# A change to a kernel

A Trainium2 kernel in raw Bass. Each change is traced through the code before it is run; then its result is given, and at the end why.

## The inputs

From the reference program:

~~~python
D_MODEL = 1024
BATCH = 1
SEQ = 256
DEPTH = 1
GRID_W = 64
CTX_LEN = 256
A_HEADS = 8
A_HEAD_DIM = 64
D_A = A_HEADS * A_HEAD_DIM
LORA_W = 64
LORA_A = 64
LORA_G = 128
B_HEADS = 8
B_HEAD_DIM = 64
D_B = B_HEADS * B_HEAD_DIM
WIN_H = 8
WIN_W = 16
N_EXPERTS = 16
N_GROUPS = 4
EXPERTS_PER_GROUP = N_EXPERTS // N_GROUPS
TOP_K = 2
D_EXPERT = 512
RMS_EPS = 1e-6
GN_EPS = 64e-5
IN_SPLITS = (D_A, D_A, D_A, 2 * LORA_W, 2 * LORA_A, LORA_G, D_B, D_B, D_B, D_MODEL, D_MODEL)
IN_COLS = sum(IN_SPLITS)
IN_OFFSETS = tuple(int(o) for o in np.cumsum(IN_SPLITS)[:-1])
DEPTH_2 = 2
HEAD_DIM = 64
POOL_WIDTH = D_MODEL // 4
POOL_WINDOWS = (2, 4, 8, 16)
N_POOL_GROUPS = len(POOL_WINDOWS)
POOL_GC = POOL_WIDTH // N_POOL_GROUPS
ATTN_WIDTH = D_MODEL - POOL_WIDTH
N_ATTN_HEADS = ATTN_WIDTH // HEAD_DIM
DIL_PATTERNS = ((128, 1), (512, 4), (2048, 16))
HEADS_PER_PATTERN = N_ATTN_HEADS // len(DIL_PATTERNS)
ROT_DIM = HEAD_DIM // 4
ROPE_THETA = 500000.0
BLK = 128
PLE_DIM = 256
def setup_inputs(seed=0):
    out = dict(first_inputs(seed))
    for name, value in second_inputs(seed + 1).items():
        if name != "x":
            out[name + "_2"] = value
    return out
def setup_inputs(seed=0):
    import zlib
    import numpy as np
    out = dict(_drawn_inputs(seed))
    spreads = {}
    factors = {'rw_w_lora_b': 5.422,
     'rw_k_k': 2.828,
     'rw_k_a': 3.783,
     'rw_ln_g': 3.91,
     'rw_ln_b': 7.392,
     'na_q_g': 8.0,
     'na_k_g': 8.0,
     'na_rpb': 3.584,
     'norm1_2': 5.631,
     'pool_scale_2': 5.9,
     'norm2_2': 8.029,
     'norm3_2': 200.0,
     'final_norm_2': 21.448,
     'p_2': 4.937,
     'w_gate_2': 7.021,
     'w_ple_2': 4.935}
    for name, (base, spread) in spreads.items():
        noise = np.random.default_rng([zlib.crc32(name.encode()), seed]).standard_normal(out[name].shape)
        drawn = base * np.exp(spread * noise) if base else spread * noise
        out[name] = jnp.asarray(drawn.astype(out[name].dtype))
    for name, factor in factors.items():
        out[name] = (out[name] * factor).astype(out[name].dtype)
    return out
~~~

## The kernel

This version passes the check below. Parts that the changes do not touch are left out, as marked.

~~~python
from contextlib import ExitStack
import itertools
import concourse.bass as bass
from concourse import mybir
F32 = mybir.dt.float32
F32R = mybir.dt.float32r
I32 = mybir.dt.int32
ALU = mybir.AluOpType
ACT = mybir.ActivationFunctionType
AX = mybir.AxisListType.X
P = 128
KB = 1024
def two_block_kernel(nc, a, out):
# ... lines 14 to 66 left out
    psum = ctx.enter_context(nc.psum_tensor("psum", [P, 8, 512], F32))
# ... lines 68 to 1647 left out
    gact = [Region(free_off + 51 * KB + 512, 8 * KB).take("gact0", [P, KT, 2, P], F32R),
# ... lines 1649 to 2032 left out
                n = P * (t + 1)
                pool.affine_select(out=m, in_=m, compare_op=ALU.is_ge, fill=NEG, base=P * t,
                                   pattern=[[-1, n]], channel_multiplier=1)
                pool.drain()
                pool.affine_select(out=m, in_=m, compare_op=ALU.is_ge, fill=NEG,
                                   base=STEPS_BACK * DIL[g] - P * t, pattern=[[1, n]], channel_multiplier=-1)
                pool.drain()
        pool.drain().then_inc(C["done"], 1)
    def counts_vector(dve):
        dve.wait_ge(C["iota"], 1)
        for g, w in enumerate(WINS):
            dve.tensor_scalar(cnt[:, g, :], cnt[:, g, :], float(w), None, ALU.min)
        dve.drain()
        dve.reciprocal(cnt[:, :, :], cnt[:, :, :])
    def masks_vector(dve):
        for g in range(3):
            dve.drain()
            dve.tensor_scalar(dand[:, :], dint[:, :], DIL[g] - 1, None, ALU.bitwise_and)
            dve.drain()
            dve.tensor_scalar(cmask[:, g, :], dand[:, :], 0, None, ALU.is_equal)
            dve.drain()
            dve.tensor_scalar(cmask[:, g, :], cmask[:, g, :], -NEG, NEG, ALU.mult, ALU.add)
        dve.drain().then_inc(C["vec"], 1)
    def angles_vector(dve):
        dve.wait_ge(C["pos_in"], 32)
        dve.tensor_copy(posf[:, :], posi[:, :])
        dve.drain()
        for t in range(NT):
            dve.tensor_scalar(ang[:, t, :], invf[:, :], posf[:, t:t + 1], None, ALU.mult)
        dve.drain()
        dve.tensor_scalar(kint[:, :, :], ang[:, :, :], 0.15915494309189535, None, ALU.mult)
        dve.drain()
        dve.tensor_copy(kflt[:, :, :], kint[:, :, :])
        dve.drain()
        af = ang[:, :, :].rearrange("p t r -> p (t r)")
        kf = kflt[:, :, :].rearrange("p t r -> p (t r)")
        for part in (6.28125, 0.0019350051879882812, 3.019915981956753e-07):
            dve.scalar_tensor_tensor(out=af, in0=kf, scalar=-part, in1=af, op0=ALU.mult, op1=ALU.add)
            dve.drain()
        dve.tensor_scalar(af, af, 3.1415925, -3.1415925, ALU.min, ALU.max)
        dve.drain().then_inc(C["ang"], 1)
    def cosines_vector(dve):
        dve.wait_ge(C["sin"], 1)
        dve.tensor_tensor(cs_t[:, 0, :, :], cs_t[:, 0, :, :], cs_t[:, 0, :, :], ALU.mult)
        dve.drain()
        dve.tensor_scalar(cs_t[:, 0, :, :], cs_t[:, 0, :, :], -2.0, 1.0, ALU.mult, ALU.add)
    def const2_scalar(act):
        act.wait_ge(C["ang"], 1)
        act.activation(cs_t[:, 0, :, :], ang[:, :, :], ACT.Sin, scale=0.5)
        act.activation(cs_t[:, 1, :, :], ang[:, :, :], ACT.Sin)
        act.drain().then_inc(C["sin"], 1)
    NLIST = E - 4
    TOPK = 2
    def n_w1(i):
        return NM + 3 * i - 1 if i > 1 else NM + 3 * i
    def n_w3(i):
        return NM + 3 * i + 1
    def n_w2(i):
        return NM + 2 if i == 0 else NM + 3 * i + (3 if i < E - 1 else 2)
    H0 = n_w1(1)
    LIST_PLACES = (3, 4, 5, 6, 14, 7, 8, 9, 10, 11, 12, 13)
    GROUPS = ((1,), (2,), (3,), (4, 5), (6, 7), (8, 9), (10, 11, 12))
    def group_of(i):
        return next(g for g, steps in enumerate(GROUPS) if i in steps)
    def column_of(i):
        return sum(slots_of(x) for x in GROUPS[group_of(i)] if x < i)
    def columns_of(g):
        return sum(slots_of(x) for x in GROUPS[g])
    def next_group(i):
        if listed(i) and i == GROUPS[group_of(i)][-1] and group_of(i) + 2 < len(GROUPS):
            return group_of(i) + 2
        return None
    def listed(i):
        return 1 <= i <= NLIST
    def place(i):
        return LIST_PLACES[i - 1] if listed(i) else E - 1 - i
    def slots_of(i):
        return slots_at(place(i))
    def row_of(i):
        return sum(slots_of(x) for x in range(1, i))
# ... lines 2113 to 2119 stand in the diff
        for h in range(2):
            if h == 0 and n - NSLOT >= H0:
                sp.wait_ge(X["fdone"], since("fdone", n - NSLOT - H0 + 1))
            else:
                sp.wait_ge(s_wdone, n - NSLOT + 1)
            ks = slice(k // 2 * h, k // 2 * (h + 1))
            sp.dma_start(dst[:, ks, :], src[:, ks, :]).then_inc(s_raw[n % NSLOT] if h else x_raw[n % NSLOT], 16)
    def high_half(act, n, h):
        if h == 0:
            act.wait_ge(x_raw[n % NSLOT], x_raw0[n % NSLOT] + 16 * ((n - H0) // NSLOT + 1))
        else:
            act.wait_ge(s_raw[n % NSLOT], 16 * (n // NSLOT + 1))
        ps = part(h, 2, 4096)
        act.activation(WH[n % NSLOT][:, ps], RAW[n % NSLOT][:, ps], ACT.Copy).then_inc(s_wh if h else X["fwh"], 1)
    def low_half(dve, n, h):
        if h == 0:
            dve.wait_ge(X["fwh"], since("fwh", n - H0 + 1))
        else:
            dve.wait_ge(s_wh, n + 1)
        ps = part(h, 2, 4096)
        dve.tensor_tensor(WL[n % NSLOT][:, ps], RAW[n % NSLOT][:, ps], WH[n % NSLOT][:, ps].bitcast(F32),
                          ALU.subtract).then_inc(s_wl if h else X["fwl"], 1)
    def both_high(act, n):
        high_half(act, n, 0)
        high_half(act, n, 1)
    def both_low(dve, n):
        low_half(dve, n, 0)
        low_half(dve, n, 1)
    def half_here(pe, n, h):
        if n < H0 or h == 1:
            pe.wait_ge(s_wl, n + 1)
        else:
            pe.wait_ge(X["fwl"], since("fwl", n - H0 + 1))
    def moe_sync(sp):
        def fixed(name):
            return a[name][0][0].rearrange("(k p) n -> p k n", p=P)
        def chosen(name, e):
            return a[name][0][bass.ds(e, 1)].rearrange("o (k p) n -> p (o k) n", p=P)
        load_panel(sp, n_w1(0), fixed("moe_w1"))
        load_panel(sp, n_w3(0), fixed("moe_w3"))
        load_panel(sp, n_w2(0), fixed("moe_w2"))
        sp.wait_ge(X["idx"], since("idx", 1))
        before = None
        for i in range(1, E):
            j = place(i)
            e = sp.value_load(idxi[0:1, j:j + 1], min_val=0, max_val=E - 1)
            load_halves(sp, n_w1(i), chosen("moe_w1", e))
            if i > 1:
                load_halves(sp, n_w2(i - 1), chosen("moe_w2", before))
            load_halves(sp, n_w3(i), chosen("moe_w3", e))
            before = e
        load_halves(sp, n_w2(E - 1), chosen("moe_w2", before))
    def list_pool(pool, g):
        if g >= 2:
            pool.wait_ge(X["gat"], since("gat", 4 * (g - 1)))
        for i in GROUPS[g]:
            j, c = place(i), column_of(i)
            n = P - c if i == GROUPS[g][-1] else slots_of(i)
            for t in range(NT):
                ins = pool.tensor_scalar(pickd[g % 2][:, t, c:c + n], slot1[:, 0:n], slotk[:, t, j:j + 1], None,
                                         ALU.is_equal)
        ins.then_inc(X["G"], 1)
    def lists_pool(pool):
        pool.memset(startp[:, :], 0.0)
        pool.drain()
        for i in range(1, NLIST + 1):
            pool.memset(startp[:, place(i):place(i) + 1], float(row_of(i) - row_of(NLIST + 1)))
        pool.wait_ge(s_h, NU_T // 2 + 2)
        pool.drain()
        pool.memset(ybuf[0][0:1, :], 0.0).then_inc(X["zero"], 1)
        pool.wait_ge(X["zero"], since("zero", 1))
        pool.dma_start(yrows[row_of(NLIST + 1):row_of(NLIST + 1) + 1, :], ybuf[0][0:1, :]).then_inc(X["zrow"], 16)
        pool.wait_ge(X["slots"], since("slots", 1))
        for g in range(3):
            list_pool(pool, g)
        for i in range(1, NLIST + 1):
            if i == 1:
                list_pool(pool, 3)
            elif next_group(i - 1) is not None and next_group(i - 1) + 2 < len(GROUPS):
                list_pool(pool, next_group(i - 1) + 2)
            n = slots_of(i)
            pool.wait_ge(X["acc"], since("acc", i + 1))
            pool.dma_start(yrows[row_of(i):row_of(i) + n, :], ybuf[i % 2][0:n, :]).then_inc(x_out[i % 2], 16)
        pool.wait_ge(X["rows"], since("rows", 1))
        pool.wait_ge(X["gat"], since("gat", 4 * len(GROUPS)))
        pool.wait_ge(X["zrow"], since("zrow", 16))
        for b in range(2):
            pool.wait_ge(x_out[b], x_out0[b] + 16 * (NLIST // 2))
        for c in range(TOPK * NT):
            pool.indirect_dma_start(out=coll[:, c, :], out_offset=None, in_=yrows[:, :],
                                    in_offset=bass.IndirectOffsetOnAxis(ap=rowi[:, c:c + 1], axis=0)
                                    ).then_inc(X["coll"], 16)
    def tokens_high(act):
        for t in range(NT):
            act.wait_ge(s_h, NU_T // 2 + t + 1)
            act.activation(htH[:, t, :], htok[:, t, :], ACT.Copy).then_inc(X["tH"], 1)
    def tokens_low(dve, t):
        dve.wait_ge(X["tH"], since("tH", t + 1))
        dve.wait_ge(s_hT, NU_T + 4)
        dve.tensor_tensor(htL[:, t, :], htok[:, t, :], htH[:, t, :].bitcast(F32), ALU.subtract).then_inc(X["tL"], 1)
    def gather_banks(g):
        return (6, 7, 0, 1) if g == 0 else (1, 3, 6, 7)
    def gather_tensor(pe, g, b0, b1):
        if b0 == 0:
            pe.wait_ge(X["G"], since("G", g + 1))
            pe.wait_ge(X["tL"], since("tL", NT))
            if g == 1:
                pe.wait_ge(X["acc"], since("acc", 1))
        for b in range(b0, b1):
            for x in range(2):
                k = 2 * b + x
                for w, ht in enumerate((htH, htL)):
                    at = P * (2 * x + w)
                    for t in range(NT):
                        ins = pe.matmul(psum[:, gather_banks(g)[b], at:at + P], ht[:, t, P * k:P * (k + 1)],
                                        pickd[g % 2][:, t, :], start=(t == 0), stop=(t == NT - 1))
            ins.then_inc(X["gat"], 1)
    def gathered(g, b):
        return gact[g % 2][:, 2 * b:2 * b + 2, :, :].rearrange("p k w n -> p (k w) n")[:, :, 0:columns_of(g)]
    def gather_out(g, b):
        return psum[:, gather_banks(g)[b], :].rearrange("p (q n) -> p q n", n=P)[:, :, 0:columns_of(g)]
    def gather_scalar(act, g, b):
        act.wait_ge(X["gat"], since("gat", 4 * g + b + 1))
        act.activation(gathered(g, b), gather_out(g, b), ACT.Copy).then_inc(X["gaA"], 1)
    def gather_vector(dve, g, b):
        dve.wait_ge(X["gat"], since("gat", 4 * g + b + 1))
# ... lines 2246 to 2252 stand in the diff
    def panel_of(n, k):
        return tuple(w[n % NSLOT][:, :].rearrange("p (k n) -> p k n", k=k) for w in (WH, WL))
    def inner_tensor(pe, i, n, bank, after=None):
        wh, wl = panel_of(n, KT)
        for k in range(KT):
            if k % (KT // 2) == 0:
                half_here(pe, n, k // (KT // 2))
            for t in range(tiles_of(i)):
                aH, aL = rows_of(i, k, t)
                ins = three_pass(pe, psum[0:rows_in(i), bank + t, :], aH, aL, wh[:, k, :], wl[:, k, :], k == 0,
                                 k == KT - 1)
            if k == KT // 2 - 1 and n >= H0:
                ins.then_inc(X["fdone"], 1)
            if k == KT // 2 - 1 and after is not None:
                after(pe)
        ins.then_inc(s_wdone, 1)
    def gate_tensor1(pe, i, after=None):
        if i > 0:
            pe.wait_ge(M["silu"], i)
        if listed(i):
            pe.wait_ge(X["gaA"], since("gaA", 2 * (group_of(i) + 1)))
            pe.wait_ge(X["gaV"], since("gaV", 2 * (group_of(i) + 1)))
        inner_tensor(pe, i, n_w1(i), 0, after=after)
    def scores_tensor(pe):
        pe.wait_ge(M["sig"], 1)
        for t in range(NT):
            i = pe.transpose(psum[:, 6, E * t:E * (t + 1)], scoT[:, P * t:P * (t + 1)], ident[0:E, 0:E])
        i.then_inc(M["scoT"], 1)
    def counts_tensor(pe):
        pe.wait_ge(X["mask"], since("mask", 1))
        for t in range(NT):
            pe.matmul(psum[:, 5, 0:E], ones[:, :], picked[:, t, :], start=(t == 0), stop=(t == NT - 1))
        pe.matmul(psum[:, 5, E:2 * E], earlier[:, :], picked[:, 0, :], start=True, stop=True)
        pe.matmul(psum[:, 5, 2 * E:3 * E], ones[:, :], picked[:, 0, :], start=True, stop=False)
        pe.matmul(psum[:, 5, 2 * E:3 * E], earlier[:, :], picked[:, 1, :], start=False, stop=True
                  ).then_inc(X["cnt"], 1)
    def turn_hidden(pe, i, t, n):
        pe.wait_ge(M["hid"], n)
        for c in range(4):
            m = rows_in(i)
            ins = pe.transpose(psum[:, 2 + t, P * c:P * c + m], hidt[0:m, t, P * c:P * (c + 1)], ident[0:m, 0:m])
        ins.then_inc(X["hT"], 1)
    def turn_tiles(pe, i):
        for t in range(tiles_of(i)):
            turn_hidden(pe, i, t, i + 1)
    def turned(i):
        return NT * i - (max(0, min(i, NLIST + 1) - 1))
    def outer_tensor(pe, i):
        n = n_w2(i)
        wh, wl = panel_of(n, 4)
        pe.wait_ge(M["hL2"], i + 1)
        if i > 0:
            pe.wait_ge(X["acc"], since("acc", i))
        for k in range(4):
            if k % 2 == 0:
                half_here(pe, n, k // 2)
            for t in range(tiles_of(i)):
                ts = slice(P * t, P * t + rows_in(i))
                for half in range(2):
                    hs = slice(PW * half, PW * (half + 1))
                    ins = three_pass(pe, psum[0:rows_in(i), 4 + 2 * t + half, :], hidH[:, k, ts], hidL[:, k, ts], wh[:, k, hs],
                                     wl[:, k, hs], k == 0, k == 3)
            if k == 1 and n >= H0:
                ins.then_inc(X["fdone"], 1)
        ins.then_inc(s_wdone, 1)
    def moe_tensor(pe):
        gate_tensor1(pe, 0, scores_tensor)
        counts_tensor(pe)
        inner_tensor(pe, 0, n_w3(0), 2)
        gather_tensor(pe, 0, 0, 2)
        for t in range(NT):
            turn_hidden(pe, 0, t, 1)
        gather_tensor(pe, 0, 2, 4)
        pe.wait_ge(X["gaA"], since("gaA", 1))
        pe.wait_ge(X["gaV"], since("gaV", 1))
        outer_tensor(pe, 0)
        gate_tensor1(pe, 1)
        gather_tensor(pe, 1, 0, 4)
        for i in range(1, E - 1):
            inner_tensor(pe, i, n_w3(i), 2)
# ... lines 2333 to 2369 left out
    def silu_scalar(act, i):
# ... lines 2371 to 2373 left out
        m, n = rows_in(i), tiles_of(i)
        act.activation(sgt[0:m, 0:n, :], psum[0:m, 0:n, :], ACT.Silu).then_inc(M["silu"], 1)
    def hidden_scalar(act, i):
        for t in range(tiles_of(i)):
            act.wait_ge(X["hT"], since("hT", turned(i) + t + 1))
            m = rows_in(i)
            ins = act.activation(hidH[:, :, P * t:P * t + m], bank3(2 + t)[:, :, 0:m], ACT.Copy)
        ins.then_inc(M["hH2"], 1)
    def rows_scalar(act, i):
# ... lines 2383 to 2387 left out
        m = slots_of(i)
        act.activation(ybuf[i % 2][0:m, :], psum[0:m, 4:6, :].rearrange("p b n -> p (b n)"), ACT.Copy
                       ).then_inc(X["acc"], 1)
    def moe_scalar(act):
# ... lines 2392 to 2402 left out
        for i in range(1, E - 1):
            if listed(i - 1):
# ... lines 2405 to 2422 left out
    def product_vector(dve, i):
        m, n = rows_in(i), tiles_of(i)
# ... lines 2425 to 2427 left out
    def hidden_vector(dve, i):
        dve.wait_ge(M["hH2"], i + 1)
        for t in range(tiles_of(i)):
            ts = slice(P * t, P * t + rows_in(i))
            ins = dve.tensor_tensor(hidL[:, :, ts], bank3(2 + t)[:, :, 0:rows_in(i)], hidH[:, :, ts].bitcast(F32), ALU.subtract)
# ... lines 2433 to 3371 left out
~~~

## The check

Each version is built for the chip and then run in the instruction-level simulator with its race detector on. The run must end, and the outputs must be finite and agree with the reference within bounds. A version can fail by a data race, a semaphore race, a deadlock, NaN or inf, wrong values, a read of memory that it has not written, or a refusal by the build. The simulator fills memory that was never written with NaN and refuses most reads of bytes that still belong to an earlier tile.

## Change 1, to the kernel above

~~~diff
--- before.py
+++ after.py
@@ -2113,7 +2113,7 @@
     def tiles_of(i):
         return 1 if listed(i) else NT
     def rows_in(i):
-        return slots_of(i) if listed(i) else P
+        return slots_of(i) if listed(i) and column_of(i) > 0 else P
     def load_halves(sp, n, src):
         k = src.shape[1]
         dst = RAW[n % NSLOT][:, :].rearrange("p (k n) -> p k n", n=src.shape[2])
@@ -2246,7 +2246,7 @@
         dve.tensor_copy(gathered(g, b), gather_out(g, b)).then_inc(X["gaV"], 1)
     def rows_of(i, k, t):
         if listed(i):
-            tile, c, n = gact[group_of(i) % 2], column_of(i), slots_of(i)
+            tile, c, n = gact[group_of(i) % 2], column_of(i), rows_in(i)
             return tile[:, k, 0, c:c + n], tile[:, k, 1, c:c + n]
         ts = slice(P * t, P * (t + 1))
         return act2H[:, k, ts], act2L[:, k, ts]
~~~

### Trace

1. Hunk one alters `rows_in(i)`: a listed step with `column_of(i) == 0` now gets P = 128 rows, where it had `slots_of(i)`. This touches PSUM banks 0, 2, 3, 4 and 5 through `inner_tensor` and `outer_tensor`, the transposes in `turn_hidden`, and the row or column extents of `sgt`, `hidt`, `hidH` and `hidL`. Hunk two alters `rows_of`: the stationary slice of `gact[group_of(i) % 2]` becomes `c:c + rows_in(i)`. No semaphore line changes.

2. Which steps change? `GROUPS = ((1,), (2,), (3,), (4, 5), (6, 7), (8, 9), (10, 11, 12))`, so column 0 belongs to i = 1, 2, 3, 4, 6, 8 and 10. Steps 5, 7, 9, 11 and 12 keep their own slot counts. For a leader the slice is 0:128, inside the declared `[P, KT, 2, P]`, so nothing leaves the tile.

3. Is 128 legal for the operands? The stationary operand holds up to 128 columns, and the output `psum[0:128, bank + t, :]` covers 128 partitions of one bank. `ident[0:m, 0:m]` becomes the whole identity, and four transposes of 128 columns fill 512 fp32, exactly one bank. `hidH[:, :, P * t:P * t + m]` with t = 0 stays below P. Unlisted steps already use these extents. Legal.

4. Could the wider outputs collide with other work? Listed steps have `tiles_of(i) = 1`, so they use banks 0, 2, 4 and 5, and gathers for g >= 1 use `(1, 3, 6, 7)`. A wider row count adds partitions in the same banks, and the waits `M["silu"]`, `M["hid"]`, `M["hL2"]` and `X["acc"]` still stand before each reuse. The transposed output at bank 2 is unchanged in bank. No new conflict is visible.

5. Are the extra output rows stored? `rows_scalar` keeps `m = slots_of(i)`, and `lists_pool` sends `ybuf[i % 2][0:n, :]` with n = `slots_of(i)`. Extra rows are therefore dropped; only their inputs can do harm.

6. Who writes the 128 columns that a leader now reads? The writes are `act.activation(gathered(g, b), gather_out(g, b), ACT.Copy)` and the matching `dve.tensor_copy`. Both end in `[:, :, 0:columns_of(g)]`. The PE computes all P columns in PSUM, since `list_pool` extends the last member with `n = P - c`, but the copy into SBUF stops at `columns_of(g)`.

7. How large is `columns_of(g)`? The body of `slots_at` is left out. Places appear to rank experts by load: 256 tokens with TOP_K = 2 give 512 assignments, so the expert at place j can hold at most 512 // (j + 1). That bound gives 128, 102, 85, 73, 34, 64, 56, 51, 46, 42, 39 and 36 for steps 1 to 12. Group totals would be 128, 102, 85, 107, 120, 97 and 117, all fitting P, which agrees with the grouping. The exact figures are an inference.

8. First trip, i = 1, group 0, `gact[0]`: 128 columns written and 128 read. It closes on `gathered` with `columns_of(0) = 128`. Its data and waits are `gaA`, `gaV` >= 2 as before.

9. Second trip, i = 2, group 1, `gact[1]`: columns 0..101 are written and 0..127 are read. Group 1 is the first gather into this buffer, so columns 102..127 of every k and both halves have no write under this name. A middle trip, i = 3 in `gact[0]`, reads 85..127 left by group 0, which is stale but written. Step 4 in `gact[1]` reads to 127 with 107 written, again exposing 107..127. The last leader, i = 10 in `gact[0]`, finds group 0's leftovers past 117.

10. Could something fill that tail beforehand? The rest of the `gact` list and the earlier occupants of its bytes are left out. No printed line clears it. If the bytes are fresh, they hold NaN; if an earlier region used them, they still hold that tensor's data. Both are reads outside what was written for this tile. NaN would make psum rows 102..127 NaN, and `turn_hidden` then feeds those rows to a transpose, but the read in `inner_tensor` comes first.

11. Do the waits cover reuse of `gact`? A later gather's copies wait for `X["gat"]`, issued on the PE after the previous user of the buffer, and matmuls complete in program order. The wider read is therefore finished before the overwrite.

12. Ranking: races, bank sharing and operand limits close. The uncovered tail of `gact[1]` at step 2 is met on every schedule, given slots below 128. The remaining doubt is an unseen initial write or tolerated stale bytes whose rows are discarded. The forecast is a refused read of unwritten or foreign bytes.

Verdict before the run: it reads memory that it has not written, or goes out of bounds (chance of passing: 22 in 100).

### Result

The version read memory that it had not written, or went out of bounds.

~~~text
RuntimeError: Attempt to read data for sbuf tensor gact1_274 (id: 231) accessed memory that's potentially conflicting with
  - yacc_203 (line 28, 
~~~

## Trying a fix

Step 9, with step 6, found this: gact1_274 (id 231) is `gact[1]`, whose unwritten tail the wider slice reads. yacc_203, line 28, is likely the earlier holder; the message is cut there. The copies must write all P columns, as `list_pool` already fills them.

~~~diff
--- before.py
+++ after.py
@@ -2236,7 +2236,7 @@
             ins.then_inc(X["gat"], 1)
     def gathered(g, b):
-        return gact[g % 2][:, 2 * b:2 * b + 2, :, :].rearrange("p k w n -> p (k w) n")[:, :, 0:columns_of(g)]
+        return gact[g % 2][:, 2 * b:2 * b + 2, :, :].rearrange("p k w n -> p (k w) n")[:, :, 0:P]
     def gather_out(g, b):
-        return psum[:, gather_banks(g)[b], :].rearrange("p (q n) -> p q n", n=P)[:, :, 0:columns_of(g)]
+        return psum[:, gather_banks(g)[b], :].rearrange("p (q n) -> p q n", n=P)[:, :, 0:P]
     def gather_scalar(act, g, b):
         act.wait_ge(X["gat"], since("gat", 4 * g + b + 1))
~~~

Each gather now copies the full 4 x 128 columns of its bank, all of them computed from written `pickd`, so every leader's slice is covered in both buffers. The waits on `X["gat"]`, `gaA` and `gaV` keep their counts. The new risks are a live neighbour's bytes in the tail, which interleaved columns make unlikely, and a left-out line that still expects the narrower row count of a leader. Chance of passing: 85 in 100.

The patched version passed the check.

The run confirms that copying all P columns removes the refused read while leaders keep 128 rows; the patched version was not run on a chip. The patch cures the fault, adds no order and gives up no part of the change; it only makes the copies wider. That `yacc` held the bytes earlier stays a guess at left-out lines. The patch is one hunk of two lines, the destination and the source of the same copies, and they have to keep the same width.

## Why change 1 failed

The rule comes from the check: most reads of bytes that still belong to an earlier tile are refused, even where the results are dropped later. Before the change `rows_of` sliced only `slots_of(i)` columns, which always lay inside the `columns_of(g)` that the copies fill. On a chip, finite leftovers would stay in their own output rows and be dropped, so likely only the checker objects (not run).

The trace in hindsight. The forecast was right. Steps 6 and 9 decided it. Step 1 wrongly lists bank 3: the change alters only listed steps, which have one tile and so use banks 0, 2, 4 and 5, as step 4 says. One detail of step 9 is false: "finds group 0's leftovers past 117". Group 4, steps 6 and 7, also fills `gact[0]`, with 120 columns by the trace's own bound, so columns 118 and 119 hold group 4's data and group 0's begin at 120. Step 7's figures are inferred from the unseen `slots_at`. Step 11 rests on left-out calls: only the gathers for groups 0 and 1 are printed in `moe_tensor`. The result settles step 10's doubt: the check refused the read of `gact[1]` and named `yacc` as potentially conflicting, so nothing had filled all those bytes for this tile beforehand. The patched version passed with full-width copies.

To carry over. When a change widens the slice that a matmul reads from a staged tile, compare it with the width of the copies that fill that tile, starting with the first fill of each buffer, even if the extra result rows are discarded.
